# A change to a kernel

A Trainium2 kernel in raw Bass. Each change is traced through the code before it is run; then its result is given, and at the end why.

## The inputs

From the reference program:

~~~python
D_MODEL = 1024
BATCH = 1
SEQ = 512
DEPTH = 1
CONV_W = D_MODEL // 2
N_HEADS = 8
HEAD_DIM = (D_MODEL - CONV_W) // N_HEADS
ATTN_W = N_HEADS * HEAD_DIM
IN_COLS = 3 * CONV_W + 3 * ATTN_W
CONV_K = 3
D_FF = 2816
PLE_DIM = 256
DILATED_PAIRS = ((128, 1), (512, 4), (2048, 16))
BLOCK = 128
EPS = 1e-6
MIX_WIDTH = D_MODEL
A_HEADS = 4
A_DV = MIX_WIDTH // 2 // A_HEADS
A_DK = A_DV // 2
B_HEADS = 4
B_DV = MIX_WIDTH // 2 // B_HEADS
B_DK = B_DV // 2
A_QK = A_HEADS * A_DK
A_V = A_HEADS * A_DV
B_QK = B_HEADS * B_DK
B_V = B_HEADS * B_DV
GLA_RANK = 16
GLA_GATE_TEMP = 16.0
CONV_W_2 = 3
CHUNK = 64
IN_WIDTHS = (2 * A_QK, A_V, A_V, 4 * A_HEADS, B_QK, B_QK, B_V, B_V, 2 * GLA_RANK)
IN_COLS_2 = 2 * A_QK + A_V + A_V + 4 * A_HEADS + B_QK + B_QK + B_V + B_V + 2 * GLA_RANK
_drawn_inputs = setup_inputs
def setup_inputs(seed=0):
    out = dict(first_inputs(seed))
    for name, value in second_inputs(seed + 1).items():
        if name != "x":
            out[name + "_2"] = value
    return out
def setup_inputs(seed=0):
    import zlib
    import numpy as np
    out = dict(_drawn_inputs(seed))
    spreads = {}
    factors = {'conv_b': 7.12,
     'ffn_conv_b': 8.0,
     'g_ple': 6.096,
     'mlstm_conv_b_2': 4.954,
     'mlstm_norm_2': 3.201,
     'gla_b_2': 34.865,
     'ffn_conv_b_2': 6.084,
     'gla_norm_2': 5.644}
    for name, (base, spread) in spreads.items():
        noise = np.random.default_rng([zlib.crc32(name.encode()), seed]).standard_normal(out[name].shape)
        drawn = base * np.exp(spread * noise) if base else spread * noise
        out[name] = __import__('jax').numpy.asarray(drawn.astype(out[name].dtype))
    for name, factor in factors.items():
        out[name] = (out[name] * factor).astype(out[name].dtype)
    return out
~~~

## The kernel

This version passes the check below. Parts that the changes do not touch are left out, as marked.

~~~python
from contextlib import ExitStack
import concourse.bass as bass
from concourse import mybir
F32 = mybir.dt.float32
F32R = mybir.dt.float32r
ALU = mybir.AluOpType
ACT = mybir.ActivationFunctionType
P = 128
T = 512
NT = T // P
D = 1024
DK = D // P
# ... lines 13 to 40 left out
        self.sem = sem
        self.base = base
UNITS = {}
# ... lines 44 to 54 left out
def tokens(j, n=1):
    return slice(j * P, (j + n) * P)
def build(nc, dram, out):
    ctx = ExitStack()
    with ctx:
# ... lines 60 to 72 left out
        SL = put("SL", [P, FC, T], F32R)
        A_at = base[0]
        AH = put("AH", [P, DK, T], F32R)
        AL = put("AL", [P, DK, T], F32R)
        RAW = put("RAW", [P, NS, UW], F32)
        WH = put("WH", [P, NS, UW], F32R)
        WL = put("WL", [P, NS, UW], F32R)
        TMP_at = base[0]
        TMP = put("TMP", [P, 4, T], F32)
        PAD = put("PAD", [P, 2, T + 2], F32)
        ACC = put("ACC", [P, T], F32)
        SQ = put("SQ", [P, 2, T], F32)
        RS = put("RS", [P, T], F32)
        PRM = put("PRM", [P, NPRM], F32)
        CST = put("CST", [P, 3, P], F32)
        COL = put("COL", [P, 256], F32)
        assert base[0] <= nc.sbuf_usable_end, (base[0], nc.sbuf_usable_end)
        IDENT, INVD, BONE = (CST[:, i, :] for i in range(3))
        YH = put("YH", [P, DK, T], F32R, S_at)
        YL = put("YL", [P, DK, T], F32R, S_at + 16 * KB)
        YC = put("YC", [P, CK, T], F32, S_at + 8 * KB)
        QT = put("QT", [P, CK, T], F32, S_at + 32 * KB)
        KT = put("KT", [P, CK, T], F32, S_at + 40 * KB)
        V = put("V", [P, NT, CW], F32, S_at + 48 * KB)
        BT = put("BT", [P, H1, T], F32, S_at + 56 * KB)
        YA = put("YA", [P, NT, CW], F32, S_at + 72 * KB)
        SC = put("SC", [P, 2, T], F32, S_at + 80 * KB)
        PT = put("PT", [P, 2, T], F32, S_at + 84 * KB)
# ... lines 101 to 106 stand in the diff
        SG = put("SG", [P, DK, T], F32, S_at + 32 * KB)
        PP = put("PP", [P, DK, T], F32, S_at + 48 * KB)
        GH = put("GH", [P, DK, T], F32R, S_at)
        GL = put("GL", [P, DK, T], F32R, S_at + 16 * KB)
        R = S_at + 32 * KB
        VB = put("VB", [P, NT, CW], F32, R)
        YB = put("YB", [P, H2, T], F32, R + 8 * KB)
        AO = put("AO", [P, NT, CW], F32, R + 16 * KB)
        Q2 = put("Q2", [P, 2, T], F32, R + 24 * KB)
        K2 = put("K2", [P, 2, T], F32, R + 28 * KB)
        XG = put("XG", [P, 2, T], F32, R + 32 * KB)
        SA = put("SA", [P, 2, T], F32, R + 36 * KB)
        QB = put("QB", [P, 2, T], F32, R + 40 * KB)
        KB_ = put("KB", [P, 2, T], F32, R + 44 * KB)
        LM = put("LM", [P, 8 * P], F32, R + 48 * KB)
        AK = put("AK", [P, 2, T], F32, R + 52 * KB)
        QS = put("QS", [P, 7, T], F32, A_at)
        KS = put("KS", [P, 7, T], F32, A_at + 14 * KB)
        AQ = put("AQ", [P, 2, T], F32, A_at + 28 * KB)
        BR = put("BR", [P, H2, T], F32, A_at)
        VA = put("VA", [P, NT, H2, DV + 1], F32, A_at + 8 * KB)
        NUM = put("NUM", [P, 2 * NT, DV + 1], F32, A_at + 17 * KB)
        YM = put("YM", [P, H2, T], F32, R + 24 * KB)
        SEL = put("SEL", [P, 8 * P], F32, R + 48 * KB)
        NEG = put("NEG", [P, 2, P], F32, R + 32 * KB)
        WT = put("WT", [P, 2, 2, T], F32, R + 36 * KB)
        MIX = put("MIX", [P, DK, T], F32, S_at + 32 * KB)
        MIX2 = put("MIX2", [P, DK, T], F32, A_at)
        PS = ctx.enter_context(nc.psum_tensor("PS", [P, 8, T], F32))
        pb = [PS[:, i, :] for i in range(8)]
        def sem(name):
            return ctx.enter_context(nc.semaphore(name))
# ... lines 139 to 150 left out
        def ge(eng, s, v, more=0):
            if isinstance(s, Stage):
                s, more = s.sem, more + s.base
            eng.wait_ge(s, v + more)
        def wait(eng, s, i, per, v):
            if not isinstance(i, int):
                ge(eng, s, i * per, v)
                if eng.engine in passed:
                    eng.sem_inc(passed[eng.engine], 1)
            elif per * i + v > 0:
                ge(eng, s, per * i + v)
        CG = COL[:, 0:128].rearrange("p (t g r) -> p t g r", t=NT, g=4)
        BSS, MSS, DN, NRM = COL[:, 128:144], COL[:, 144:160], COL[:, 164:172], COL[:, 172:204]
        CUM = (XG[:, 0, :], XG[:, 1, :], YB[:, 2, :], YB[:, 3, :])
        GATE = ((TMP[:, 2, :], TMP[:, 3, :]), (TMP[:, 0, :], TMP[:, 1, :]),
                (AQ[:, 0, :], AQ[:, 1, :]), (AK[:, 0, :], AK[:, 1, :]))
        KQ = ((TMP[:, 0, :], TMP[:, 1, :]), (XG[:, 0, :], XG[:, 1, :]))
        ROW = (AQ[0:8, 0, :], AQ[0:8, 1, :], AK[0:8, 0, :], AK[0:8, 1, :])
        MROWS = (PAD[0:8, 1, 0:T], SQ[0:8, 0, :])
        EPS_C, EPS64_C, ONE_C = prm("eps", 0), prm("eps", 1), prm("eps", 2)
        s_raw = [sem(f"s_raw{i}") for i in range(NS)]
        s_hi = sem("s_hi")
        s_split = sem("s_split")
        s_used = sem("s_used")
        s_xin = [sem(f"s_xin{i}") for i in range(4)]
        s_prm = sem("s_prm")
        s_cst = sem("s_cst")
        s_bt = sem("s_bt")
        s_out = sem("s_out")
        s_pad = sem("s_pad")
        s_vc = sem("s_vc")
        s_ac = sem("s_ac")
        ALL = ("mix", "ffn", "ple", "mix2", "post", "ffn2", "fpost")
        SPLIT = tuple(n for n in ALL if n not in ("post", "fpost"))
        def stages(w, names, per):
            s = sem(f"s_{w}")
            return {n: Stage(s, per * i) for i, n in enumerate(names)}
        s_x = stages("x", ("ffn", "ple", "mix2", "ffn2", "fpost"), DK)
        s_gh, s_gl = stages("gh", SPLIT, DK), stages("gl", SPLIT, DK)
        s_sq, s_acc = stages("sq", ALL, DK), stages("acc", ALL, DK)
# ... lines 191 to 196 stand in the diff
            sem(f"s_{w}") for w in ("s", "sc", "nm", "e", "pt", "ptc", "pv", "ya", "yss", "yan", "yt", "yh"))
        s_ynh = sem("s_ynh")
        FS = {"ffn": {}, "ffn2": {}}
        for w in ("pad", "t1", "ta", "t3", "act", "up", "h", "sh", "sl"):
            s_chunk = sem(f"s_ffn_{w}")
            FS["ffn"][w], FS["ffn2"][w] = Stage(s_chunk, 0), Stage(s_chunk, FC)
        s_pin, s_ph, s_pl, s_pgt, s_sg, s_pm, s_ppj, s_pp = (
            sem(f"s_{w}") for w in ("pin", "ph", "pl", "pgt", "sg", "pm", "ppj", "pp"))
        DIST = (TMP[:, 2, :], TMP[:, 3, :], ACC[:])
        s_gr = sem("s_gr")
        s_gx = sem("s_gx")
        s_brr, s_bsr, s_ym, s_yg = sem("s_brr"), sem("s_bsr"), sem("s_ym"), sem("s_yg")
        s_ysr = sem("s_ysr")
        s_num = sem("s_num")
        s_ybr = sem("s_ybr")
        s_y2p = sem("s_y2p")
        STAB = (TMP[:, 2:4, :], KB_)
        TBANK = (7, 0, 1, 7, 0, 1, 7, 4)
        s_mn = sem("s_mn")
        OWN = 3
        s_lz = sem("s_lz")
        SBANK = (1, 6)
        PBANK = (2, 3, 7, 1)
        s_mix, s_mix2, s_bcc = sem("s_mix"), sem("s_mix2"), sem("s_bcc")
        (s_sel, s_row, s_rw8, s_gabs, s_stk, s_stt, s_cols, s_dup, s_kqf, s_gpr, s_lax, s_la, s_xg, s_lm) = (
            sem(f"s_{w}") for w in ("sel", "row", "rw8", "gabs", "stk", "stt", "cols", "dup", "kqf", "gpr", "lax",
                                      "la", "xg", "lm"))
# ... lines 224 to 245 left out
        def each_unit(eng, step, start=0, limit=NU):
            for u0, iters, widths in runs(start, limit):
                n = len(widths)
                first = 1 if u0 == 0 or iters == 1 else 0
                if first:
                    for j in range(n):
                        step(u0, 0, n, j, widths[j])
                    if u0 == 0 and eng.engine == nc.sync.engine:
                        eng.dma_start(BT[:], dram["bias"]).then_inc(s_bt, 16)
                if iters > first:
                    with eng.Fori(first, iters) as i:
                        for j in range(n):
                            step(u0, i, n, j, widths[j])
        @block.sync
        def _(sp):
# ... lines 261 to 264 left out
            def load(u0, i, n, j, width):
                slot = (u0 + j) % NS
                wait(sp, s_split, i, n, u0 + j - NS + 1)
                if isinstance(i, int):
                    src = dram["w"][u0 + j + n * i, :, 0:width]
                else:
                    src = dram["w"][bass.ds(i * n + (u0 + j), 1), :, 0:width].rearrange("o p w -> p (o w)")
                sp.dma_start(RAW[:, slot, 0:width], src).then_inc(s_raw[slot], 16)
                if u0 == 0 and isinstance(i, int):
# ... lines 274 to 278 left out
            for k in range(DK):
                ge(sp, s_x["fpost"], k + 1)
# ... lines 281 to 283 left out
        def _(pool):
            def split(u0, i, n, j, width):
                slot = (u0 + j) % NS
                wait(pool, s_used, i, n, u0 + j - NS + 1)
                wait(pool, s_raw[slot], i, 16 * n // NS, 16 * ((u0 + j) // NS + 1))
                nc.gpsimd.tensor_scalar(WH[:, slot, 0:width], RAW[:, slot, 0:width], 1.0, 1.0, ALU.mult, ALU.mult).then_inc(s_hi, 1)
                wait(pool, s_hi, i, n, u0 + j + 1)
# ... lines 291 to 296 left out
            for i in range(NT):
                nc.gpsimd.tensor_tensor(YA[:, i, :], YA[:, i, :], YS[:, i:i + 1].to_broadcast([P, CW]), ALU.mult
# ... lines 299 to 307 left out
            def distance(h, l):
# ... lines 309 to 317 left out
                ref = x[:, :, b - 1:b].to_broadcast([P, T // (2 * b), 2 * b])
# ... lines 319 to 338 left out
            for h in range(H2):
                y = YB[:, h, :].rearrange("p (i c) -> p i c", i=NT)
                r = BSS[:, NT * h:NT * h + NT].rearrange("p (i o) -> p i o", o=1).to_broadcast([P, NT, DV])
# ... lines 342 to 348 left out
            def over_rms(n, mix, done, tiles):
                ge(pool, s_rs[n], 1)
                pool.wait_ge(done, DK)
                for m in tiles:
                    nc.gpsimd.tensor_tensor(mix[:, m, :], mix[:, m, :], RS[:], ALU.mult).then_inc(s_mn, 1)
            over_rms("post", MIX, s_mix, range(DK))
            each_unit(pool, split, UNITS["ffn2"][0] + NS, NU)
            over_rms("fpost", MIX2, s_mix2, range(OWN, DK))
        @block.tensor
        def _(pe):
# ... lines 359 to 364 left out
            def col_tiles(u, slots, tiles, o, hi, lo, each=None, start=True, stop=True):
                s = u % NS
                for n, k in zip(slots, tiles):
                    if each is not None:
                        ge(pe, each, k + 1)
                    c = tokens(n)
# ... lines 371 to 375 left out
            def side_by_side(u0, banks, hi, lo, each, before):
                for n in range(len(banks)):
                    ready(u0 + n)
                for k in range(DK):
                    if k in before:
                        before[k]()
                    ge(pe, each, k + 1)
                    for n, b in enumerate(banks):
                        s = (u0 + n) % NS
                        ins = mm3(pb[b], WH[:, s, tokens(k)], WL[:, s, tokens(k)], hi[:, k, :], lo[:, k, :],
                                  k == 0, k == DK - 1)
                        if k == DK - 1:
                            ins.then_inc(s_used, 1)
            def row_unit(u, n, hi, lo, banks=4, each=None):
                s = u % NS
                if each is not None:
                    ge(pe, each, 2 * n + 2)
                for t in range(NT):
                    for kk in range(2):
                        k = 2 * n + kk
                        c = slice(kk * T, (kk + 1) * T)
                        ins = mm3(pb[banks + t], hi[:, k, tokens(t)], lo[:, k, tokens(t)], WH[:, s, c], WL[:, s, c],
                                  k == 0, k == DK - 1)
                return ins
            def statistic(n, with_columns=False, bank=6):
                ge(pe, s_acc[n], DK)
                ins = nc.tensor.matmul(pb[bank], INVD, ACC[:], start=True, stop=True)
                if with_columns:
                    for t in range(NT):
# ... lines 405 to 410 stand in the diff
                pe.wait_ge(s_zsq, u + 1)
                if u >= 2:
                    pe.wait_ge(s_hsd, u - 1)
                nc.tensor.matmul(pb[2 + u % 2], BONE, TMP[:, 2 + u % 2, :], start=True, stop=True
                                 ).then_inc(s_hms, 1)
            for u in range(8):
                ready(u0 + u)
                if u >= 2:
                    pe.wait_ge(s_z, u - 1)
                col_unit(u0 + u, pb[u % 2], AH, AL, s_gl["mix"] if u == 0 else None).then_inc(s_used, 1)
                if u == 0:
                    statistic("mix", True)
                if u >= 1:
                    head_sums(u - 1)
            for n in range(4):
                u = UNITS["v"][0] + n
                ready(u)
                if n == 0:
                    ge(pe, s_sd["mix"], 1)
                    pe.wait_ge(s_rcd, 1)
                row_unit(u, n, AH, AL).then_inc(s_used, 1)
                if n == 0:
                    head_sums(7)
            steps = NT * H1
            def score_step(n):
                i, h = NT - 1 - n // H1, n % H1
                w, hp, ht = (i + 1) * P, (h % 2) * HD, h // 2
# ... lines 438 to 442 left out
                nc.tensor.matmul(pb[2 + n % 2][:, 0:w], QT[hp:hp + HD, ht, tokens(i)], KT[hp:hp + HD, ht, 0:w],
                                 start=True, stop=True).then_inc(s_s, 1)
            def turn_step(n):
# ... lines 446 to 451 left out
                for j in range(i + 1):
                    ins = nc.tensor.transpose(pb[4 + n % 2][:, tokens(j)], SC[:, n % 2, tokens(j)], IDENT)
                ins.then_inc(s_pt, 1)
            def value_step(n):
# ... lines 456 to 459 left out
                for j in range(i + 1):
                    ins = nc.tensor.matmul(pb[6 + n % 2][:, 0:HD], PT[:, n % 2, tokens(j)],
                                           V[:, j, h * HD:(h + 1) * HD], start=(j == 0), stop=(j == i))
                ins.then_inc(s_pv, 1)
            for n in range(steps + 2):
                if n < steps:
                    score_step(n)
                    for t in range(3 * n, 3 * n + 3):
# ... lines 468 to 475 left out
                        ins = mm3(pb[cu % 2], WH[:, u % NS, tokens(k)], WL[:, u % NS, tokens(k)],
                                  AH[:, k, :], AL[:, k, :], k == 0, k == DK - 1)
# ... lines 478 to 483 left out
            pe.wait_ge(s_ycacc, CK)
            pe.wait_ge(s_cuf, 12)
            nc.tensor.matmul(pb[0], INVD, ACC[:], start=True, stop=True).then_inc(s_ycms, 1)
            def turn_attention():
                pe.wait_ge(s_ptc, steps)
                pe.wait_ge(s_ya, steps)
                for i in range(NT):
                    pe.wait_ge(s_yan, i + 1)
                    for b in range(CK):
                        ins = nc.tensor.transpose(pb[4 + b][:, tokens(i)], YA[:, i, tokens(b)], IDENT)
                ins.then_inc(s_yt, 1)
            pe.wait_ge(s_ycsd, 1)
            pe.wait_ge(s_sc, steps)
            side_by_side(UNITS["wo"][0], range(NS), YH, YL, s_yl, {CK: turn_attention})
            for m in range(NS, DK):
                ready(UNITS["wo"][0] + m)
                ge(pe, s_x["ffn"], m - NS + 1)
                col_unit(UNITS["wo"][0] + m, pb[m % NS], YH, YL).then_inc(s_used, 1)
            def ffn(f, norm, down, free):
                S, u0 = FS[f], UNITS[f][0]
                def chunks(i):
                    for j in range(2):
                        for w, s in enumerate((S["pad"], S["up"])):
                            u = u0 + 2 * j + w
                            wait(pe, s_split, i, NS, u + 1)
                            wait(pe, s, i, 2, j - 1)
                            col_unit(u, pb[2 * j + w], AH, AL).then_inc(s_used, 1)
                if f == "ffn2":
# ... lines 512 to 518 stand in the diff
                def down_pair(i):
                    for j in range(2):
                        k0 = 0
                        wait(pe, free, i, 2, j - 1)
                        for q, nt in enumerate(DOWN_TILES):
                            u = u0 + NS * j + q
                            wait(pe, s_split, i, 2 * NS, u + 1)
                            if q == 3 and isinstance(i, int) and j == 0:
                                ge(pe, S["sl"], FC)
                            ins = col_tiles(u, range(nt), range(k0, k0 + nt), pb[4 + j], SH, SL,
                                            start=(q == 0), stop=(q == 3))
                            ins.then_inc(s_used, 1)
                            k0 += nt
                ge(pe, S["sl"], FC - 1)
                down_pair(0)
                with pe.Fori(1, DK // 2) as i:
                    down_pair(i)
            ffn("ffn", "ffn", "down", s_x["ple"])
            pe.wait_ge(s_pl, 2)
            for m in range(DK):
                u = UNITS["pproj"][0] + m // 4
                ready(u)
                if m >= 4:
                    pe.wait_ge(s_pp, m - 3)
                ins = col_tiles(u, range(2 * (m % 4), 2 * (m % 4) + 2), range(2), pb[PBANK[m % 4]], PH, PL)
                if m % 4 == 3:
                    ins.then_inc(s_used, 1)
                else:
                    ins.then_inc(s_ppj, 1)
                if m == 3:
                    statistic("ple")
            for m in range(DK):
# ... lines 551 to 556 left out
                col_unit(u, pb[m % 2], AH, AL, s_gl["ple"] if m == 0 else None).then_inc(s_used, 1)
# ... lines 558 to 567 left out
            ge(pe, s_sd["ple"], 1)
            for n in range(2):
                u = UNITS["bva"][0] + n
                ready(u)
                row_unit(u, n, GH, GL, each=s_gl["mix2"]).then_inc(s_used, 1)
# ... lines 573 to 575 left out
            col_unit(u, pb[0], GH, GL, s_gl["mix2"]).then_inc(s_used, 1)
            statistic("mix2", True, bank=2)
            for n in range(2, 4):
# ... lines 579 to 581 left out
                if n == 2:
                    pe.wait_ge(s_row, 1)
                    pe.wait_ge(s_sel, 16)
                    ge(pe, s_sd["mix2"], 1)
# ... lines 586 to 596 left out
            for t in range(NT):
                ins = nc.tensor.transpose(pb[3][:, tokens(t)], SA[:, 0, tokens(t)], IDENT)
            ins.then_inc(s_stt, 1)
            def level_step(h, j):
# ... lines 601 to 610 left out
                for l in range(8):
                    k, q = (KS[:, l, tokens(j)], QS[:, l, tokens(j)]) if l < 7 else \
                        (K2[:, h % 2, tokens(j)], Q2[:, h % 2, tokens(j)])
# ... lines 614 to 618 left out
                for l, tiles in ((0, slice(2 * P, T) if j < 2 else slice(0, 2 * P)), (1, tokens(j ^ 1))):
                    ins = nc.tensor.matmul(pb[0][:, tiles], KB_[:, l, tokens(j)], QB[:, l, tiles],
                                           start=True, stop=True)
                ins.then_inc(s_gb, 1)
            def mix_step(h, j):
# ... lines 624 to 631 left out
                for i in range(NT):
                    ins = nc.tensor.matmul(pb[3][:, tokens(i)], SA[:, j % 2, tokens(i)],
# ... lines 634 to 674 left out
            def lstm_scores(n):
# ... lines 676 to 682 left out
                nc.tensor.matmul(pb[2 + n % 2], AK[hp:hp + HD, ht, tokens(j)], AQ[hp:hp + HD, ht, :],
                                 start=True, stop=True).then_inc(s_ms2, 1)
            def lstm_mix(n):
# ... lines 686 to 690 left out
                for d in range(2):
                    pe.wait_ge(s_sw, 2 * n + d + 1)
                    tiles = range(j, NT) if d == 0 else range(0, j + 1)
                    for i in tiles:
                        m = NT * d + i
                        first = j == (0 if d == 0 else i) and m % 3 == 0
                        ins = nc.tensor.matmul(state_bank(d, i), WT[:, n % 2, d, tokens(i)], VA[:, j, h, :],
# ... lines 698 to 712 left out
            def turn_output(n):
# ... lines 714 to 720 left out
                for i in range(NT):
                    ins = nc.tensor.transpose(pb[TBANK[n]][:, tokens(i)], src[:, tokens(i)], IDENT)
# ... lines 723 to 737 left out
                    turn_output(3)
                elif n == 3 * H2 + 3:
                    for m in range(4, 7):
                        turn_output(m)
                if n:
                    lstm_mix(n - 1)
            pe.wait_ge(s_sw, 2 * NT * H2)
            pe.wait_ge(s_y2l, 2)
            u0 = UNITS["wo2"][0]
            order = (4, 5, 6, 7, 0, 1, 2, 3)
            for n in range(NS):
                ready(u0 + n)
            for q, k in enumerate(order):
                if q == 5:
                    pe.wait_ge(s_num, H2)
                    turn_output(7)
                if k >= H2:
                    pe.wait_ge(s_y2p, k - H2 + 1)
                else:
                    pe.wait_ge(s_y2l, k + 1)
                for n in range(NS):
                    s = (u0 + n) % NS
                    ins = mm3(pb[n], WH[:, s, tokens(k)], WL[:, s, tokens(k)], YH[:, k, :], YL[:, k, :],
                              q == 0, q == DK - 1)
                    if q == DK - 1:
                        ins.then_inc(s_used, 1)
            for m in range(NS, DK):
# ... lines 765 to 774 stand in the diff
            def link(ins):
                n_ac[0] += 1
                ins.then_inc(s_ac, 1)
                act.wait_ge(s_ac, n_ac[0])
            A = nc.scalar.activation
            def norm_tile(n, gain, i, per, j, hi, x=None, split=True):
                src = at(X, i, j, per) if x is None else x
                if split:
                    wait(act, s_x[n], i, per, j + 1)
                    A(at(hi, i, j, per), src, ACT.Copy, scale=prm_at(gain, 0, i, per, j)).then_inc(s_gh[n].sem, 1)
                wait(act, s_acc[n], i, per, j - 1)
                A(SQ[:, j % 2, :], src, ACT.Square).then_inc(s_sq[n].sem, 1)
# ... lines 787 to 792 stand in the diff
                    act.wait_ge(s_xin[k // 2], 16)
                A(AH[:, k, :], X[:, k, :], ACT.Copy, scale=prm("g_mix", k)).then_inc(s_gh["mix"].sem, 1)
                if k >= 2:
                    ge(act, s_acc["mix"], k - 1)
                A(SQ[:, k % 2, :], X[:, k, :], ACT.Square).then_inc(s_sq["mix"].sem, 1)
            norm_root("mix")
            A(RC, pb[7][:, 0:NT], ACT.Sqrt, bias=EPS_C).then_inc(s_rcd, 1)
            def head_root(u):
                act.wait_ge(s_hms, u + 1)
                q = u < CK
                A(SC[:, u % 2, :], pb[2 + u % 2], ACT.Sqrt, bias=EPS64_C if q else EPS_C,
                  scale=1.0 if q else 1.0 / HD).then_inc(s_hsd, 1)
            for u in range(8):
                act.wait_ge(s_z, u + 1)
                if u >= 2:
                    act.wait_ge(s_hms, u - 1)
                A(TMP[:, 2 + u % 2, :], TMP[:, u % 2, :], ACT.Square).then_inc(s_zsq, 1)
                if u >= 1:
                    if u >= 3:
                        act.wait_ge(s_qk, u - 2)
                    head_root(u - 1)
            act.wait_ge(s_qk, 6)
            head_root(7)
            act.wait_ge(s_rc, 1)
            act.wait_ge(s_used, UNITS["v"][0] + 4)
            for t in range(NT):
                A(V[:, t, :], pb[4 + t], ACT.Copy, scale=RC[:, t:t + 1]).then_inc(s_v, 1)
            def conv_first(j):
# ... lines 821 to 826 left out
                A(TMP[:, 2, :], PAD[:, 0, 0:T], ACT.Identity, bias=prm("cb", j), scale=prm("cw", j)
                  ).then_inc(s_c0, 1)
            def conv_square(j):
                act.wait_ge(s_yc, j + 1)
                if j == 0:
                    ge(act, s_ms["mix"], 1)
# ... lines 833 to 840 left out
            for n in range(steps + 1):
                if n < steps:
                    w = (NT - n // H1) * P
                    act.wait_ge(s_nm, n + 1)
                    A(SC[:, n % 2, 0:w], SC[:, n % 2, 0:w], ACT.Exp, bias=NM[:, n:n + 1],
# ... lines 846 to 861 left out
            link(A(YS, YS, ACT.Sqrt, bias=EPS_C, scale=1.0 / CW))
            act.wait_ge(s_ycms, 1)
            A(TMP[:, 3, :], pb[0], ACT.Sqrt, bias=EPS_C, scale=float(D) / CW).then_inc(s_ycsd, 1)
# ... lines 865 to 874 left out
            x_tiles("ffn", "g_ffn", AH)
            def ffn(f, norm, func, down):
                S = FS[f]
                norm_root(norm)
                def chunk(i, j):
                    wait(act, S["pad"], i, 2, j + 1)
                    wait(act, S["h"], i, 2, j - 1)
                    A(TMP[:, j, :], PAD[:, j, 0:T], ACT.Identity, bias=prm_at("fcb" + sfx, 0, i, 2, j),
# ... lines 883 to 893 left out
                u0 = UNITS[down][0]
                if f == "ffn":
                    ge(act, S["sl"], FC)
# ... lines 897 to 900 left out
                def tile(i, j):
                    if f == "ffn":
                        norm_tile("ple", "g_ple", i, 2, j, AH)
                    else:
                        wait(act, s_used, i, 2 * NS, u0 + NS * (j + 1))
                        norm_tile("fpost", None, i, 2, j, None, x=pb[4 + j], split=False)
# ... lines 907 to 914 left out
            for m in range(DK):
# ... lines 916 to 920 left out
                if m == 3:
                    norm_root("ple")
# ... lines 923 to 929 left out
            norm_root("mix2", 2)
            A(RC, pb[3][:, 0:NT], ACT.Sqrt, bias=EPS_C).then_inc(s_rcd, 1)
            act.wait_ge(s_row, 1)
            rows = slice(0, 8)
            A(ROW[0], SQ[rows, 0, :], ACT.Identity, bias=prm("gib", 0, rows)).then_inc(s_gabs, 1)
            link(A(ROW[1], SQ[32:40, 0, :], ACT.Identity, bias=prm("gfb", 0, slice(32, 40))))
            link(A(ROW[2], ROW[1], ACT.Abs))
            link(A(ROW[2], ROW[2], ACT.Exp, scale=-1.0))
            def stack_rows():
                act.wait_ge(s_gabs, 2)
                for g, src in enumerate((ROW[2], ROW[1], SQ[rows, 1, :], ACC[rows, :])):
# ... lines 941 to 956 left out
            def gate_exp(h):
                gate, log = GATE[h]
                act.wait_ge(s_gpr, h + 1)
                A(gate, pb[2 * (h // 2) + 2 + h % 2], ACT.Identity, bias=prm("glab", h)).then_inc(s_gr, 1)
# ... lines 961 to 963 left out
            def gate_log(h):
                act.wait_ge(s_gx, h + 1)
                A(GATE[h][1], GATE[h][1], ACT.Ln, bias=ONE_C).then_inc(s_lax, 1)
            gate_exp(0)
            gate_exp(1)
            A(ROW[2], ROW[2], ACT.Ln, bias=ONE_C[rows]).then_inc(s_rw8, 1)
# ... lines 970 to 986 left out
            def conv_pair(m):
                dst = (AQ if m < 2 else AK)[:, m % 2, :]
                act.wait_ge(s_apad, m + 1)
                A(dst, PAD[:, 0, 0:T], ACT.Identity, bias=prm("mcb", m), scale=prm("mcw", m)).then_inc(s_a1, 1)
# ... lines 991 to 1036 left out
            A(BSS, BSS, ACT.Sqrt, bias=EPS_C, scale=1.0 / DV).then_inc(s_gn, 1)
# ... lines 1038 to 1057 left out
            def scaled_states(h):
                act.wait_ge(s_hb, h + 1)
                for i in range(NT):
                    m = NT + i
                    ins = A(TMP[:, h % 2, tokens(i)], NUM[:, m, 0:DV], ACT.Copy, scale=DN[:, m:m + 1])
                ins.then_inc(s_hst, 1)
            stabilisers_copied(0)
            for n in range(NT * H2 + 1):
                if n < NT * H2:
# ... lines 1067 to 1069 left out
                    for d in range(2):
# ... lines 1071 to 1073 left out
                        if off.stop > off.start:
                            A(WT[:, n % 2, d, off], STAB[h % 2][:, d, off], ACT.Exp, bias=c)
                        A(WT[:, n % 2, d, tokens(j)], WT[:, n % 2, d, tokens(j)], ACT.Exp).then_inc(s_w, 1)
                    if j == 2 and h < H2 - 1:
                        stabilisers_copied(h + 1)
                if n and n % NT == 0:
                    h = n // NT - 1
                    act.wait_ge(s_mo, n)
                    if h:
                        act.wait_ge(s_hf, h)
                    for b, c in ((0, 3), (1, 3), (2, 2)):
                        ins = A(NUM[:, 3 * b:3 * b + c, :].rearrange("p q c -> p (q c)"),
                                PS[:, 4 + b, 0:c * (DV + 1)], ACT.Copy)
                    ins.then_inc(s_num, 1)
                if n % NT == 1 and n > 1:
                    scaled_states(n // NT - 1)
                if n == 3 * H2 + 1:
                    act.wait_ge(s_brr, H2)
                    for m in range(H2):
                        A(BR[:, m, :], BR[:, m, :], ACT.Silu).then_inc(s_br, 1)
                    act.wait_ge(s_ybq, 2)
                    A(MSS[:, 0:3 * NT], MSS[:, 0:3 * NT], ACT.Sqrt, bias=EPS_C, scale=1.0 / DV).then_inc(s_gn, 1)
                if n == 3 * H2 + 2:
                    high_gated(range(0, 3))
                if n == 3 * H2 + 3:
                    high_gated(range(3, 4))
                    high_turned(range(0, 3))
            scaled_states(H2 - 1)
            act.wait_ge(s_ybq, 3)
            A(MSS[:, 3 * NT:], MSS[:, 3 * NT:], ACT.Sqrt, bias=EPS_C, scale=1.0 / DV).then_inc(s_gn, 1)
            high_turned(range(3, 4))
            for m in range(DK):
# ... lines 1106 to 1115 stand in the diff
            n_vc = [0]
            def link(ins):
                n_vc[0] += 1
                ins.then_inc(s_vc, 1)
                dve.wait_ge(s_vc, n_vc[0])
            def low(n, gain, i, per, j, hi, lo):
                wait(dve, s_gh[n], i, per, j + 1)
                V_.scalar_tensor_tensor(at(lo, i, j, per), at(X, i, j, per), prm_at(gain, 0, i, per, j),
                                        at(hi, i, j, per).bitcast(F32), ALU.mult, ALU.subtract
                                        ).then_inc(s_gl[n].sem, 1)
            def add_square(n, i, per, j):
                wait(dve, s_sq[n], i, per, j + 1)
                if isinstance(i, int) and i == 0 and j == 0:
                    V_.tensor_copy(ACC[:], SQ[:, 0, :]).then_inc(s_acc[n].sem, 1)
                else:
                    wait(dve, s_acc[n], i, per, j)
                    V_.tensor_tensor(ACC[:], ACC[:], SQ[:, j % 2, :], ALU.add).then_inc(s_acc[n].sem, 1)
            def norm_reciprocal(n, columns=0):
                ge(dve, s_sd[n], 1)
                V_.reciprocal(RS[:], RS[:]).then_inc(s_rs[n].sem, 1)
                ge(dve, s_rs[n], 1)
# ... lines 1137 to 1142 stand in the diff
                low("mix", "g_mix", k // 2, 2, k % 2, AH, AL)
                add_square("mix", k // 2, 2, k % 2)
            norm_reciprocal("mix", 1)
            gq = UNITS["qk"][0]
            def normed(u):
                dve.wait_ge(s_hsd, u + 1)
                r = SC[:, u % 2, :]
                link(V_.reciprocal(r, r))
                V_.scalar_tensor_tensor((QT if u < CK else KT)[:, u % CK, :], TMP[:, u % 2, :],
                                        prm("qg" if u < CK else "kg"), r, ALU.mult, ALU.mult).then_inc(s_qk, 1)
            for u in range(8):
                dve.wait_ge(s_used, gq + u + 1)
                if u >= 2:
                    normed(u - 2)
                    dve.wait_ge(s_qk, u - 1)
                    dve.wait_ge(s_zsq, u - 1)
                V_.tensor_tensor(TMP[:, u % 2, :], pb[u % 2], RS[:], ALU.mult).then_inc(s_z, 1)
            for u in (6, 7):
                normed(u)
            uc = UNITS["conv"][0]
            def conv_c(j):
                dve.wait_ge(s_used, uc + 3 * j + 1)
                V_.tensor_tensor(TMP[:, 0, :], pb[(3 * j) % 2], RS[:], ALU.mult).then_inc(s_cuf, 1)
            def conv_x(j):
                dve.wait_ge(s_used, uc + 3 * j + 2)
                V_.tensor_tensor(TMP[:, 1, :], pb[(3 * j + 1) % 2], RS[:], ALU.mult).then_inc(s_cuf, 1)
                dve.wait_ge(s_cuf, 3 * j + 2)
                V_.tensor_tensor(PAD[:, 0, 2:T + 2], TMP[:, 0, :], TMP[:, 1, :], ALU.mult).then_inc(s_cx, 1)
            def conv_b(j):
# ... lines 1172 to 1178 left out
                V_.tensor_tensor(YC[:, j, :], t, RS[:], ALU.mult).then_inc(s_yc, 1)
            def conv_sum(j):
                dve.wait_ge(s_ycsq, j + 1)
                if j == 0:
                    V_.tensor_copy(ACC[:], SQ[:, 0, :]).then_inc(s_ycacc, 1)
                else:
                    dve.wait_ge(s_ycacc, j)
                    V_.tensor_tensor(ACC[:], ACC[:], SQ[:, j % 2, :], ALU.add).then_inc(s_ycacc, 1)
            def attention_out(n):
                i, h = NT - 1 - n // H1, n % H1
                dve.wait_ge(s_e, n + 1)
                link(V_.reciprocal(RD[:, n:n + 1], DEN[:, n:n + 1]))
# ... lines 1191 to 1220 left out
            V_.reciprocal(YS, YS).then_inc(s_ysr, 1)
            dve.wait_ge(s_ycsd, 1)
            link(V_.reciprocal(TMP[:, 3, :], TMP[:, 3, :]))
# ... lines 1224 to 1236 left out
            for m in range(DK):
                dve.wait_ge(s_used, UNITS["wo"][0] + m + 1)
                V_.tensor_tensor(X[:, m, :], X[:, m, :], pb[m % NS], ALU.add).then_inc(s_x["ffn"].sem, 1)
                if m:
                    low("ffn", "g_ffn", (m - 1) // 2, 2, (m - 1) % 2, AH, AL)
                    add_square("ffn", (m - 1) // 2, 2, (m - 1) % 2)
            add_square("ffn", 3, 2, 1)
            low("ffn", "g_ffn", 3, 2, 1, AH, AL)
            def ffn(f, norm, down):
                S, u0 = FS[f], UNITS[f][0]
                sfx, o = ("", 2) if f == "ffn" else ("2", 1)
                norm_reciprocal(norm)
                def up(i, j):
                    wait(dve, s_used, i, NS, u0 + 2 * j + 2)
                    wait(dve, S["sl"], i, 2, j - 1)
                    V_.tensor_tensor(TMP[:, 2 + j, :], pb[2 * j + 1], RS[:], ALU.mult).then_inc(S["up"].sem, 1)
                def chunk(i, j):
                    wait(dve, s_used, i, NS, u0 + 2 * j + 1)
                    wait(dve, S["t3"], i, 2, j - 1)
                    V_.tensor_tensor(PAD[:, j, o:o + T], pb[2 * j], RS[:], ALU.mult).then_inc(S["pad"].sem, 1)
# ... lines 1257 to 1280 left out
                u0 = UNITS[down][0]
# ... lines 1282 to 1286 left out
                def tile(i, j):
                    if f == "ffn":
                        wait(dve, s_used, i, 2 * NS, u0 + NS * (j + 1))
                        V_.tensor_tensor(at(X, i, j, 2), at(X, i, j, 2), pb[4 + j], ALU.add
                                         ).then_inc(s_x["ple"].sem, 1)
                        low("ple", "g_ple", i, 2, j, AH, AL)
                        add_square("ple", i, 2, j)
                    else:
                        add_square("fpost", i, 2, j)
# ... lines 1296 to 1301 left out
            norm_reciprocal("ple")
# ... lines 1303 to 1306 left out
            for m in range(DK + 2):
                if m < DK:
# ... lines 1309 to 1311 left out
                    V_.tensor_tensor(TMP[:, m % 2, :], pb[m % 2], RS[:], ALU.mult).then_inc(s_pgt, 1)
# ... lines 1313 to 1321 left out
            norm_reciprocal("mix2", 2)
            rows = slice(0, 8)
            dve.wait_ge(s_used, UNITS["small"][0] + 1)
            V_.tensor_tensor(SQ[:, 0, :], pb[0], RS[:], ALU.mult).then_inc(s_row, 1)
            V_.memset(SA[:, 0, :], 0.0)
            dve.wait_ge(s_rw8, 1)
            LF, IG, B, BRV = ROW[3], ROW[0], SQ[rows, 1, :], ACC[rows, :]
# ... lines 1329 to 1338 left out
            def projected(pair, bank):
                for n in range(2):
                    dve.wait_ge(s_used, UNITS[f"kq{pair}"][0] + n + 1)
                    V_.tensor_tensor(KQ[pair][n], pb[bank + n], RS[:], ALU.mult).then_inc(s_dup, 1)
# ... lines 1343 to 1370 left out
            def conv_tile(m):
# ... lines 1372 to 1374 left out
                V_.tensor_tensor(PAD[:, 0, 1:T + 1], pb[4 + m % 2], RS[:], ALU.mult).then_inc(s_apad, 1)
# ... lines 1376 to 1383 left out
            for h in range(H2):
# ... lines 1385 to 1395 left out
                for j in range(NT):
# ... lines 1397 to 1403 left out
                    V_.tensor_reduce(SA[:, j % 2, tokens(j)], masked.rearrange("p l c -> p c l"),
# ... lines 1405 to 1410 left out
            def gated(h):
                for i in range(NT):
                    ins = V_.scalar_tensor_tensor(YM[:, h, tokens(i)], YM[:, h, tokens(i)],
                                                  MSS[:, NT * h + i:NT * h + i + 1], AO[:, i, tokens(h)],
# ... lines 1415 to 1425 left out
            V_.reciprocal(BSS, BSS).then_inc(s_bsr, 1)
            dve.wait_ge(s_zero, 32)
            dve.wait_ge(s_go, 4 * NT)
            def exponents(n):
# ... lines 1430 to 1434 left out
                for d in range(2):
                    c = CG[:, j, d, h + H2 * d:h + H2 * d + 1]
                    V_.scalar_tensor_tensor(WT[:, n % 2, d, tokens(j)], STAB[h % 2][:, d, tokens(j)], c, NEG[:, d, :],
# ... lines 1438 to 1447 left out
            def state_out(h):
# ... lines 1449 to 1455 left out
                V_.reciprocal(DN, DN).then_inc(s_hb, 1)
            def state_sum(h):
                dve.wait_ge(s_hst, h + 1)
                for i in range(NT):
                    ins = V_.scalar_tensor_tensor(YM[:, h, tokens(i)], NUM[:, i, 0:DV], DN[:, i:i + 1],
                                                  TMP[:, h % 2, tokens(i)], ALU.mult, ALU.add)
# ... lines 1462 to 1466 left out
            def gate_read(m):
                dve.wait_ge(s_used, UNITS["br"][0] + m + 1)
                V_.tensor_tensor(BR[:, m, :], pb[7], RS[:], ALU.mult).then_inc(s_brr, 1)
# ... lines 1470 to 1479 left out
                                            YH[:, m, :].bitcast(F32), ALU.mult, ALU.subtract).then_inc(s_y2l, 1)
            for n in range(NT * H2 + 1):
                if n and n % 3 == 0 and n <= 3 * H2:
                    gate_read(n // 3 - 1)
                if n < NT * H2:
                    exponents(n)
                if n:
                    weighted(n - 1)
                    if n % NT == 0:
                        state_out(n // NT - 1)
                    if n % NT == 1 and n > 1:
                        state_sum(n // NT - 1)
                if n == 3 * H2 + 1:
                    yb_gated(range(0, 3))
                if n == 3 * H2 + 2:
                    yb_gated(range(3, 4))
                    dve.wait_ge(s_gn, 2)
                    link(V_.reciprocal(MSS[:, 0:3 * NT], MSS[:, 0:3 * NT]))
                    for h in range(3):
                        gated(h)
                if n == 3 * H2 + 3:
                    low_turned(range(0, 3))
            state_sum(H2 - 1)
            V_.memset(PAD[:, 1, 0:1], 0.0)
            dve.wait_ge(s_gn, 3)
            link(V_.reciprocal(MSS[:, 3 * NT:], MSS[:, 3 * NT:]))
            gated(3)
# ... lines 1507 to 1513 stand in the diff
                if m:
                    low("ffn2", "fpre2", (m - 1) // 2, 2, (m - 1) % 2, AH, AL)
                    add_square("ffn2", (m - 1) // 2, 2, (m - 1) % 2)
# ... lines 1517 to 1523 stand in the diff
                    link(V_.tensor_tensor(MIX2[:, m, :], MIX2[:, m, :], RS[:], ALU.mult))
                else:
                    dve.wait_ge(s_mn, DK + m - OWN + 1)
                V_.tensor_tensor(X[:, m, :], X[:, m, :], MIX2[:, m, :], ALU.add).then_inc(s_x["fpost"].sem, 1)
def _masks(np):
    r = np.arange(P)
    consts = np.zeros((P, 3, P), np.float32)
    consts[:, 0] = np.eye(P)
    consts[:, 1] = 1.0 / D
    consts[:, 2] = r[:, None] // HD == r[None] // HD
    dist = r[:, None] - np.arange(T)[None] + (T - P)
    seen = ((dist <= 128).astype(int) + (dist % 4 == 0) + (dist % 16 == 0)) * (dist >= 0)
    log = np.where(seen > 0, np.log(np.maximum(seen, 1)), -1e30)
    slopes = 2.0 ** -(8.0 * np.arange(1, H1 + 1) / H1)
    bias = (log[:, None] - slopes[None, :, None] * np.maximum(dist, 0)[:, None]).astype(np.float32)
    masks = np.zeros((P, 8, P), np.float32)
    for l, b in enumerate(SMALL):
        masks[:, l] = r[:, None] // (2 * b) == r[None] // (2 * b)
    masks[:, 7] = np.eye(P)
    sel = np.zeros((P, 8, P), np.float32)
    for i in range(8):
        sel[i, i] = -1.0
    neg = np.zeros((P, 2, P), np.float32)
    neg[:, 0] = np.where(r[:, None] <= r[None], 0.0, -1e30)
    neg[:, 1] = np.where(r[:, None] >= r[None], 0.0, -1e30)
    return consts, bias, masks.reshape(P, 8 * P), sel.reshape(P, 8 * P), neg
def _column_units(np, w):
# ... lines 1551 to 1607 left out
def kernel(**inputs):
# ... lines 1609 to 1613 left out
    consts, bias, masks, sel, neg = _masks(np)
    tiles = lambda v: np.ascontiguousarray(v.T.reshape(-1, P, T).transpose(1, 0, 2))
    arrays = {"x": tiles(a["x"][0]), "p": tiles(a["p"][0, 0]), "w": w, "gla_w": gw, "params": prm,
              "consts": consts, "bias": bias, "masks": masks, "selectors": sel, "negmask": neg}
# ... lines 1618 to 1625 left out
~~~

## The check

Each version is built for the chip and then run in the instruction-level simulator with its race detector on. The run must end, and the outputs must be finite and agree with the reference within bounds. A version can fail by a data race, a semaphore race, a deadlock, NaN or inf, wrong values, a read of memory that it has not written, or a refusal by the build. The simulator fills memory that was never written with NaN and refuses most reads of bytes that still belong to an earlier tile.

## Change 1, to the kernel above

~~~diff
--- before.py
+++ after.py
@@ -101,6 +101,7 @@
         RC = COL[:, 252:256]
         MX, NM, DEN, RD = (COL[:, 32 * i:32 * i + 32] for i in range(1, 5))
         YS = COL[:, 160:164]
+        RT = COL[:, 248:252]
         PIN = put("PIN", [P, 2, T], F32, TMP_at)
         PH = put("PH", [P, 2, T], F32R, TMP_at + 4 * KB)
         PL = put("PL", [P, 2, T], F32R, TMP_at)
@@ -191,6 +192,7 @@
         s_ms, s_sd, s_rs = stages("ms", ALL, 1), stages("sd", ALL, 1), stages("rs", ALL, 1)
         s_z, s_zsq, s_hms, s_hsd, s_qk = (sem(f"s_{w}") for w in ("z", "zsq", "hms", "hsd", "qk"))
         s_v, s_rc, s_rcd = sem("s_v"), sem("s_rc"), sem("s_rcd")
+        s_rtd, s_rt, s_rb = sem("s_rtd"), sem("s_rt"), sem("s_rb")
         s_cuf, s_cx, s_c0, s_yc, s_ycsq, s_ycacc, s_ycms, s_ycsd, s_yn, s_yl = (
             sem(f"s_{w}") for w in ("cuf", "cx", "c0", "yc", "ycsq", "ycacc", "ycms", "ycsd", "yn", "yl"))
         s_s, s_sc, s_nm, s_e, s_pt, s_ptc, s_pv, s_ya, s_yss, s_yan, s_yt, s_yh = (
@@ -405,6 +407,16 @@
                         ins = nc.tensor.matmul(pb[bank + 1][:, t:t + 1], ACC[:, tokens(t)], INVD[:, 0:1],
                                                start=True, stop=True)
                 ins.then_inc(s_ms[n].sem, 1)
+            def root_of_columns(n, count):
+                ge(pe, s_acc[n], DK)
+                for t in range(NT):
+                    ins = nc.tensor.matmul(pb[7][:, t:t + 1], ACC[:, tokens(t)], INVD[:, 0:1], start=True, stop=True)
+                ins.then_inc(s_ms[n].sem, 1)
+                pe.wait_ge(s_rt, count)
+                for t in range(NT):
+                    ins = nc.tensor.matmul(pb[6][:, tokens(t)], RT[:, t:t + 1].to_broadcast([P, P]), IDENT,
+                                           start=True, stop=True)
+                ins.then_inc(s_rb, 1)
             pe.wait_ge(s_cst, 16)
             u0 = UNITS["qk"][0]
             def head_sums(u):
@@ -512,7 +524,7 @@
                     pe.wait_ge(s_mix, DK)
                 else:
                     ge(pe, s_x["ffn"], DK)
-                side_by_side(u0, range(4), AH, AL, s_gl[norm], {DK - 1: lambda: statistic(norm)})
+                side_by_side(u0, range(4), AH, AL, s_gl[norm], {2: lambda: statistic(norm)})
                 with pe.Fori(1, FC // 2) as i:
                     chunks(i)
                 u0 = UNITS[down][0]
@@ -765,10 +777,10 @@
                 ready(u0 + m)
                 pe.wait_ge(s_mix, m - NS + 1)
                 col_unit(u0 + m, pb[m % NS], YH, YL).then_inc(s_used, 1)
-            statistic("post")
-            ge(pe, s_sd["post"], 1)
+            root_of_columns("post", 1)
+            ge(pe, s_rs["post"], 1)
             ffn("ffn2", "ffn2", "down2", s_mix2)
-            statistic("fpost")
+            root_of_columns("fpost", 2)
         @block.scalar
         def _(act):
             n_ac = [0]
@@ -787,6 +799,9 @@
             def norm_root(n, bank=6):
                 ge(act, s_ms[n], 1)
                 A(RS[:], pb[bank], ACT.Sqrt, bias=EPS_C).then_inc(s_sd[n].sem, 1)
+            def column_root(n):
+                ge(act, s_ms[n], 1)
+                A(RT, pb[7][:, 0:NT], ACT.Sqrt, bias=EPS_C).then_inc(s_rtd, 1)
             act.wait_ge(s_prm, 16)
             for k in range(DK):
                 if k % 2 == 0:
@@ -1106,10 +1121,10 @@
                 act.wait_ge(s_used, UNITS["wo2"][0] + m + 1)
                 norm_tile("post", None, m // 2, 2, m % 2, None, x=pb[m % NS], split=False)
                 A(MIX[:, m, :], pb[m % NS], ACT.Copy, scale=prm("post2", m)).then_inc(s_mix, 1)
-            norm_root("post")
+            column_root("post")
             x_tiles("ffn2", "fpre2", AH)
             ffn("ffn2", "ffn2", ACT.Gelu_apprx_tanh, "down2")
-            norm_root("fpost")
+            column_root("fpost")
         @block.vector
         def _(dve):
             V_ = nc.vector
@@ -1137,6 +1152,12 @@
                 if columns:
                     dve.wait_ge(s_rcd, columns)
                     V_.reciprocal(RC, RC).then_inc(s_rc, 1)
+            def column_reciprocal(n, count):
+                dve.wait_ge(s_rtd, count)
+                V_.reciprocal(RT, RT).then_inc(s_rt, 1)
+                dve.wait_ge(s_rb, count)
+                V_.tensor_copy(RS[:], pb[6]).then_inc(s_rs[n].sem, 1)
+                ge(dve, s_rs[n], 1)
             link(V_.memset(PAD[:], 0.0))
             dve.wait_ge(s_prm, 16)
             for k in range(DK):
@@ -1507,7 +1528,7 @@
             low_turned(range(3, 4))
             for m in range(DK):
                 add_square("post", m // 2, 2, m % 2)
-            norm_reciprocal("post")
+            column_reciprocal("post", 1)
             for m in range(DK):
                 dve.wait_ge(s_mn, m + 1)
                 V_.tensor_tensor(X[:, m, :], X[:, m, :], MIX[:, m, :], ALU.add).then_inc(s_x["ffn2"].sem, 1)
@@ -1517,7 +1538,7 @@
             add_square("ffn2", 3, 2, 1)
             low("ffn2", "fpre2", 3, 2, 1, AH, AL)
             ffn("ffn2", "ffn2", "down2")
-            norm_reciprocal("fpost")
+            column_reciprocal("fpost", 2)
             dve.wait_ge(s_mix2, DK)
             for m in range(DK):
                 if m < OWN:
~~~

### Trace

1. The hunks in order:
   - `RT = COL[:, 248:252]`: a new four-column view in COL.
   - New semaphores `s_rtd`, `s_rt`, `s_rb`.
   - PE `root_of_columns(n, count)`: writes `pb[7]` columns 0 to 3, increments `s_ms[n].sem`, waits `s_rt`, writes all of `pb[6]`, increments `s_rb`.
   - In `ffn`, the statistic of `side_by_side` moves from k = 7 to k = 2.
   - The PE tail: `statistic("post")` and `statistic("fpost")` become `root_of_columns`; the wait on `s_sd["post"]` becomes one on `s_rs["post"]`.
   - ACT `column_root`: reads `pb[7][:, 0:NT]`, writes RT, increments `s_rtd`.
   - The ACT tail: `norm_root` for "post" and "fpost" becomes `column_root`.
   - DVE `column_reciprocal`: RT in place, `s_rt`; wait `s_rb`; copy `pb[6]` to RS; increment `s_rs[n].sem`.
   - The DVE tail: `norm_reciprocal` for "post" and "fpost" becomes `column_reciprocal`.

2. RT bytes. Columns 248 to 251 sit just below `RC = COL[:, 252:256]`. The named views printed are CG 0:128, BSS 128:144, MSS 144:160, YS 160:164, DN 164:172, NRM 172:204, and MX/NM/DEN/RD in 32:160. None reaches 248, and COL is 256 wide, so the view is in bounds. Its first access is the ACT write in `column_root("post")`, and the later readers wait on `s_rtd`, then `s_rt`. No read of unwritten bytes arises among the printed names.

3. Arithmetic of the broadcast. The column matmul gives `pb[7][p, t]` = sum over k of ACC[k, 128t+p] / 1024, the mean square of token 128t+p. ACT takes the root with EPS, and DVE the reciprocal. Then a matmul with stationary `RT[:, t:t+1].to_broadcast([P, P])` and moving IDENT gives out[m, n] = sum over k of RT[k, t] times I[k, n] = RT[n, t]. This is the same on every partition m, which is what RS must hold. The Trainium skill states a matmul as `lhsT.T @ rhs`, which fits. Both operands are fp32 in SBUF and each output is 128 columns of one bank, so the operands are legal.

4. Does several `start=True` in one bank destroy earlier columns? The Trainium skill's PSUM page says `first_mm` clears bits and not data, over the whole bank and the quadrants written. Each of the four writes is a complete group on disjoint columns, so nothing is accumulated afterwards and the data survives.

5. Bank 6 and 7 hazards at "post". PE writes `pb[7]` after `ge(pe, s_acc["post"], DK)` and after the wo2 matmuls, which had waited on `s_y2p` and `s_y2l`. Some readers of the `turn_output` banks (TBANK holds 7 three times) stand in lines left out, but PE consumes the turned tiles they make first. `pb[6]` of the state banks is covered by `pe.wait_ge(s_num, H2)`. The read of `pb[6]` by `V_.tensor_copy(RS[:], pb[6])` is closed by `ge(pe, s_rs["post"], 1)` before the next statistic writes bank 6.

6. Moving the statistic to k = 2. `statistic(norm)` waits `s_acc[norm]` ≥ DK plus its base. Does any of those eight squares need PE matmuls for k ≥ 2? For "ffn", PE first waits `ge(pe, s_x["ffn"], DK)`; ACT squares and DVE sums then need only X and SQ. For "ffn2", X comes from `s_mn`, which Pool produces after `s_rs["post"]` and `s_mix`; no later PE work enters. The wait is early and costs time, yet it forms no cycle.

7. ACC reuse. DVE's next write of ACC is `add_square("ffn2", 0, ...)`, after `column_reciprocal("post", 1)`, whose `dve.wait_ge(s_rtd, 1)` follows `s_ms`, hence the column matmuls' completion. RS is next written by ACT in `norm_root("ffn2")`, after `s_acc["ffn2"]` is full, and that follows `s_mn` reaching DK, hence Pool's reads of RS. Ordered.

8. Stage counters. The printed definitions are `return {n: Stage(s, per * i) for i, n in enumerate(names)}`, one semaphore for all names, and in `ge`: `s, more = s.sem, more + s.base` then `eng.wait_ge(s, v + more)`. With `s_ms, s_sd, s_rs = stages("ms", ALL, 1), ...` and ALL = mix 0, ffn 1, ple 2, mix2 3, post 4, ffn2 5, fpost 6, every name must be incremented in turn. Which of the three still are?
   - `s_ms`: "post" is incremented by `root_of_columns`, `ins.then_inc(s_ms[n].sem, 1)`. After it the value is 5, and "ffn2" makes it 6. Intact.
   - `s_rs`: "post" is incremented by `tensor_copy(...).then_inc(s_rs[n].sem, 1)`. Intact.
   - `s_sd`: the printed increment is in `norm_root`, `.then_inc(s_sd[n].sem, 1)`. `column_root` increments `s_rtd` instead, so "post" contributes none.

9. Counting `s_sd` by hand. `norm_root("mix")` gives 1, "ffn" 2, "ple" 3, `norm_root("mix2", 2)` 4. Then "post" goes through `column_root`: still 4. ACT proceeds to `ffn("ffn2", ...)`, where `norm_root("ffn2")` waits `s_ms` ≥ 1 + 5 = 6, which is met, and raises `s_sd` to 5. DVE in `ffn("ffn2", ...)` calls `norm_reciprocal("ffn2")`, whose first line is `ge(dve, s_sd[n], 1)`, a wait for 1 + 5 = 6. The value stands at 5.

10. Can anything else supply the sixth increment? The only later norm root is "fpost", and it too is now a `column_root`. DVE holds the `up` and `pad` work of the second feed-forward behind this wait. PE's `Fori` then waits on `S["pad"]` and `S["up"]`, and ACT's `chunk` on `S["pad"]`. All stop. The earlier waits, "mix" to "mix2" with bases 0 to 3, are still met at 1 to 4, so the run does get as far as the second feed-forward.

11. Weighing. Values, banks and buffers of the new broadcast close on the printed lines. The lost `s_sd` increment is certain on every schedule: DVE waits for 6 while the semaphore ends at 5. No race or refusal was found ahead of it. The forecast is a hang in the second feed-forward's norm.

Verdict before the run: it deadlocks (chance of passing: 3 in 100).

### Result

The version deadlocked.

~~~text
DeadlockException: Deadlock detected!
simulate(): machine quiescent with 48 timeline(s) still parked — deadlock:
  core 0 I-4669: parked on SemWait { wait: SyncWait { sync_type: semaphore, id: 162, ant_name: Some("s_ffn_pad"), wait_mode: sem_ge_reg, wait_value: None, wait_reg: Some("PE_tmp_4666") }, receive_overhead_ns: 29 }
  core 0 I-4686: park
~~~

## Trying a fix

Step 9 found this fault. Step 10 accounts for the message's first entry: I-4669, a PE wait on `s_ffn_pad` with its count in `PE_tmp_4666`, starves behind DVE's wait for 6 on `s_sd`. I-4686's entry is cut. `column_root` must supply the stage's `s_sd` increment.

~~~diff
--- before.py
+++ after.py
@@ -193,5 +193,5 @@
         s_z, s_zsq, s_hms, s_hsd, s_qk = (sem(f"s_{w}") for w in ("z", "zsq", "hms", "hsd", "qk"))
         s_v, s_rc, s_rcd = sem("s_v"), sem("s_rc"), sem("s_rcd")
-        s_rtd, s_rt, s_rb = sem("s_rtd"), sem("s_rt"), sem("s_rb")
+        s_rt, s_rb = sem("s_rt"), sem("s_rb")
         s_cuf, s_cx, s_c0, s_yc, s_ycsq, s_ycacc, s_ycms, s_ycsd, s_yn, s_yl = (
             sem(f"s_{w}") for w in ("cuf", "cx", "c0", "yc", "ycsq", "ycacc", "ycms", "ycsd", "yn", "yl"))
@@ -802,5 +802,5 @@
             def column_root(n):
                 ge(act, s_ms[n], 1)
-                A(RT, pb[7][:, 0:NT], ACT.Sqrt, bias=EPS_C).then_inc(s_rtd, 1)
+                A(RT, pb[7][:, 0:NT], ACT.Sqrt, bias=EPS_C).then_inc(s_sd[n].sem, 1)
             act.wait_ge(s_prm, 16)
             for k in range(DK):
@@ -1154,5 +1154,5 @@
                     V_.reciprocal(RC, RC).then_inc(s_rc, 1)
             def column_reciprocal(n, count):
-                dve.wait_ge(s_rtd, count)
+                ge(dve, s_sd[n], 1)
                 V_.reciprocal(RT, RT).then_inc(s_rt, 1)
                 dve.wait_ge(s_rb, count)
~~~

Now "post" raises `s_sd` to 5, "ffn2" to 6 and "fpost" to 7, the counts that DVE waits for. The increment for "ffn2" follows DVE's wait for "post" through `s_acc`, so no semaphore race appears. RT, RS and banks 6 and 7 stay ordered as before. The remaining risk is a second fault behind the hang, such as a left-out use of COL columns 248 to 251. Chance of passing: 90 in 100.

The patched version passed the check.

The pass confirms that the count was the fault and that no second fault shows behind it in the simulator; the patched version was not run on a chip. The patch cures the fault: the root's completion is still what DVE waits for, now counted on `s_sd`. It keeps the column root, the broadcast and the earlier statistic.

## Why change 1 failed

The deciding rule comes from the kernel's code: `stages` gives all seven names of `s_sd` one semaphore, and `ge` adds the base, so a wait for a later name counts one increment from each earlier one. Before the change, `norm_root("post")` supplied the increment of "post". A chip would hang as well: the semaphore can never reach the count; this was not run.

The trace in hindsight. Steps 8 and 9 decided it, and both hold. Step 5's "PE consumes the turned tiles they make first" rested on left-out lines; the pass of the patched version, with the same bank use, supports it in the simulator. Step 2's claim that RT is free covers only printed names, and the pass fits it. The pass also shows that the statistic at k = 2 forms no cycle, as step 6 said.

To carry over. Where several phases share one semaphore at fixed bases, and a change removes one phase's increments or moves them to another semaphore, recount the shared one for each later phase that still waits on it.
